# A change to a kernel

A Trainium2 kernel in raw Bass. Each change is traced through the code before it is run; then its result is given, and at the end why.

## The inputs

From the reference program:

~~~python
D_MODEL = 1024
BATCH = 1
SEQ = 512
DEPTH = 1
SSD_EXPAND = 2
D_INNER = SSD_EXPAND * D_MODEL
SSD_HEAD_DIM = 64
SSD_HEADS = D_INNER // SSD_HEAD_DIM
SSD_GROUPS = 8
SSD_STATE = 128
SSD_CONV = 5
SSD_CHUNK = 128
CONV_DIM = D_INNER + 2 * SSD_GROUPS * SSD_STATE
ATTN_HEAD_DIM = 64
ATTN_Q_HEADS = D_MODEL // ATTN_HEAD_DIM
ATTN_KV_HEADS = 4
ATTN_WIDTH = ATTN_Q_HEADS * ATTN_HEAD_DIM
KV_WIDTH = ATTN_KV_HEADS * ATTN_HEAD_DIM
WINDOW = 128
BLOCK = 128
N_BUCKETS = 32
MAX_DISTANCE = 128
D_FF = 4 * D_MODEL
EPS = 1e-6
IN_SPLITS = (D_INNER, CONV_DIM, 2 * SSD_HEADS, ATTN_WIDTH, KV_WIDTH, KV_WIDTH, 2 * D_MODEL)
N_IN = sum(IN_SPLITS)
N_MEM = 256
MIX_WIDTH = D_MODEL
M_HEADS = 4
M_WIDTH = MIX_WIDTH // 2
M_DV = M_WIDTH // M_HEADS
M_DK = M_DV // 2
CONV_K = 4
CHUNK = 64
F_BIAS_LO = 3.0
F_BIAS_HI = 6.0
A_HEADS = 4
A_DV = 128
A_WIDTH = A_HEADS * A_DV
Q_LORA = 256
KV_LORA = 128
NOPE_DIM = 128
ROPE_DIM = 64
A_QK = NOPE_DIM + ROPE_DIM
ROPE_THETA = 10000.0
X_HEADS = 4
def setup_inputs(seed=0):
    out = dict(first_inputs(seed))
    for name, value in second_inputs(seed + 1).items():
        if name != "x":
            out[name + "_2"] = value
    return out
def setup_inputs(seed=0):
    import zlib
    import numpy as np
    out = dict(_drawn_inputs(seed))
    spreads = {}
    factors = {'d_skip': 2.787,
     'attn_sink': 8.0,
     'norm_mix_g_2': 4.614,
     'conv_b_2': 7.895,
     'b_igate_2': 64.0,
     'm_out_g_2': 8.0,
     'cq_norm_g_2': 8.0,
     'ckv_norm_g_2': 6.325,
     'qk_norm_q_2': 8.0,
     'qk_norm_k_2': 8.0,
     'a_out_g_2': 7.409,
     'norm_x_g_2': 8.0,
     'norm_mem_g_2': 8.0,
     'xq_norm_g_2': 8.0,
     'xk_norm_g_2': 8.0,
     'norm_ffn_g_2': 4.51}
    for name, (base, spread) in spreads.items():
        noise = np.random.default_rng([zlib.crc32(name.encode()), seed]).standard_normal(out[name].shape)
        drawn = base * np.exp(spread * noise) if base else spread * noise
        out[name] = __import__('jax').numpy.asarray(drawn.astype(out[name].dtype))
    for name, factor in factors.items():
        out[name] = (out[name] * factor).astype(out[name].dtype)
    return out
~~~

## The kernel

This version passes the check below. Parts that the changes do not touch are left out, as marked.

~~~python
from contextlib import ExitStack
import numpy as np
import concourse.bass as bass
from concourse import mybir
F32 = mybir.dt.float32
F32R = mybir.dt.float32r
I32 = mybir.dt.int32
ALU = mybir.AluOpType
ACT = mybir.ActivationFunctionType
AX = mybir.AxisListType
P = 128
S = 512
T = S // P
# ... lines 14 to 17 left out
D_INNER, GROUPS, STATE, HEADS, HD = 2048, 8, 128, 32, 64
R = HEADS // GROUPS
# ... lines 20 to 38 left out
def build_program(nc, io, out):
    ctx = ExitStack()
    with ctx:
# ... lines 42 to 44 left out
        def sem(name):
            if name not in semaphores:
                semaphores[name] = ctx.enter_context(nc.semaphore(name))
            return semaphores[name]
# ... lines 49 to 53 left out
        with nc.sbuf_tensor("a_free_hi", [P, 16, S], F32) as a_free_hi, nc.sbuf_tensor("a_free_lo", [P, 16, S], F32) as a_free_lo:
# ... lines 55 to 59 left out
        banks = [ctx.enter_context(nc.psum_tensor(f"bank{i}", [P, 512], F32)) for i in range(8)]
# ... lines 61 to 71 left out
        small = sb("small", [P, 128])
# ... lines 73 to 76 left out
        def A(off, n):
            return arena[:, off:off + n]
# ... lines 79 to 156 left out
        def cols_act(act, first, last, bank):
            act.wait_ge(col_turned, 1 if first == 0 else 2)
            for i in range(first, last):
                n = col_tile_rows(i)
                act.activation(cols[:, i * P:i * P + n], bank[:, (i - first) * P:(i - first) * P + n], ACT.Copy)
# ... lines 162 to 238 left out
        L_gate_m = [Linear(1, DB, 256, [0, 128], column_panels(w_in2, 1024, 1))]
        L_ukv = Linear(1, 1, 1024, [0] * 2 * T, lambda i: rows_of(io["w_ukv_2"][0]))
        L_gate_m.append(Linear(1, DB, 256, [0, 128], column_panels(w_in2, 1280, 1)))
# ... lines 242 to 278 left out
        def dve_link(ins):
            steps["dve"] += 1
            ins.then_inc(dve_steps, 1)
            nc.vector.wait_ge(dve_steps, steps["dve"])
        def counted(semaphore, before):
            return lambda k: (semaphore, before + k + 1)
        def pe_panel(pe, L, i, j0, X, koff=0, ntok=S, only=None, ready=None, ks=None):
# ... lines 286 to 291 left out
            for j, off in enumerate(L.offs):
                if only is not None and j != only:
# ... lines 294 to 324 left out
        def pe_panel_with_root(pe, L, i):
            pe_panel(pe, L, i, i, h_x, only=0)
            root_sum_pe(pe)
            pe_panel(pe, L, i, i, h_x, only=1, ks=range(0, 4))
            root_row_pe(pe)
            pe_panel(pe, L, i, i, h_x, only=1, ks=range(4, DB))
        def pe_panel_tokens(pe, L, i, j0, X, only=None, width=None):
            xh, xl = X
            slot = (L.p0 + j0) % 2
            width = width or L.w
            pe.wait_ge(split_ready, L.p0 + i + 1)
            for j in range(T // 2):
                if only is not None and j != only:
                    continue
                blk = L.b0 + i * L.nb + j
                pe.wait_ge(acc_free, blk - 3)
                for t in range(2):
                    tok = slice((2 * j + t) * P, (2 * j + t + 1) * P)
                    for k in range(L.kb):
                        wh, wl = (w[:, slot, k * width:(k + 1) * width] for w in (w_hi, w_lo))
                        for n, (a, b) in enumerate(((xh, wh), (xl, wh), (xh, wl))):
                            mm = pe.matmul(banks[blk % 4][:, t * width:(t + 1) * width], a[:, k, tok], b,
                                           start=(k == 0 and n == 0), stop=(k == L.kb - 1 and n == 2))
                mm.then_inc(acc_ready, 1)
# ... lines 349 to 367 left out
        h_x = (h_hi, h_lo)
# ... lines 369 to 383 left out
        def act_to_features(act, dst, d0, nb, gain, tiles, ring=banks[4:8], first=0):
            for b in range(first, nb):
# ... lines 386 to 388 left out
                scale = gain(b) if gain else 1.0
                act.activation(dst[0][:, d0 + b, 0:tiles * P], ring[b % len(ring)][:, 0:tiles * P], ACT.Copy,
                               scale=scale).then_inc(tp_hi, 1)
        def dve_to_features(dve, dst, d0, nb, gain, tiles, ring=banks[4:8], first=0):
            for b in range(first, nb):
# ... lines 394 to 399 left out
                if gain:
                    ins = dve.scalar_tensor_tensor(lo, src, gain(b), hi, ALU.mult, ALU.subtract)
                else:
                    ins = dve.tensor_tensor(lo, src, hi, ALU.subtract)
# ... lines 404 to 407 left out
        ss, var, rstd = small[:, 0:16], small[:, 16:32], small[:, 32:48]
        def act_row_stats(act, pieces, n, landed=None):
            c = rs_n["act"]
            rs_n["act"] += 1
            for i, (src, scratch) in enumerate(pieces):
                if landed:
                    act.wait_ge(landed[i], 16)
                act.activation(scratch, src, ACT.Square, accum_out=ss[:, i:i + 1])
# ... lines 416 to 418 left out
        def dve_row_stats(dve, n, width, per=1):
# ... lines 420 to 422 left out
            src = ss[:, 0:n]
            if per > 1:
                dve_link(dve.tensor_reduce(var[:, 0:n], ss[:, 0:n * per].rearrange("p (n k) -> p n k", k=per), AX.X, ALU.add))
# ... lines 426 to 433 left out
        nx_sq, nx_acc, nx_sum, nx_root, nx_hi, nx_lo, nx_add = (sem(f"nx_{k}") for k in ("sq", "acc", "sum", "root", "hi", "lo", "add"))
# ... lines 435 to 440 left out
        nx_n = {k: 0 for k in ("sq", "acc", "sum", "root", "rooted", "hd")}
# ... lines 442 to 472 left out
        def root_act(act):
            nx_n["root"] += 1
            act.wait_ge(nx_sum, nx_n["root"])
            act.activation(nstat, banks[4][:, 0:T], ACT.Sqrt, scale=1.0 / D, bias=eps_col).then_inc(nx_root, 1)
# ... lines 477 to 488 left out
        NORM_ROW = {"mix2": a_free_lo[:, 14, :], "norm_x": A(3072, 512)}
        RROW = NORM_ROW["mix2"]
        def unscaled_act(act, gain, ready, dst=h_x, slow=False):
            for b in range(DB):
                act.wait_ge(*ready(b))
                act.activation(dst[0][:, b, :], xT[:, b, :], ACT.Copy, scale=colv(gain, b)).then_inc(nx_hi, 1)
# ... lines 495 to 501 left out
            else:
                nx_n["root"] += 1
        def unscaled_dve(dve, gain, b, dst=h_x):
            dve.wait_ge(nx_hi, nx_n["hd"] + 1)
            nx_n["hd"] += 1
            dve.scalar_tensor_tensor(dst[1][:, b, :], xT[:, b, :], colv(gain, b), dst[0][:, b, :].bitcast(F32), ALU.mult, ALU.subtract).then_inc(nx_lo, 1)
# ... lines 508 to 542 left out
        XSQUARE = a_free_hi[:, 0:8, :].rearrange("p (t b) s -> p t (b s)", t=T)
        x_landed = [sem(f"x_landed{t}") for t in range(T)]
        x_rstd, x_scaled = sem("x_rstd"), sem("x_scaled")
        def start_pe(pe):
            pe.wait_ge(x_scaled, T)
            for b in range(DB + 1):
                if b < DB:
                    pe_to_features(pe, XIN, T, b + 1, first=b)
                if b:
                    pe_panel(pe, L_dt, 0, 0, h_x, ready=counted(tp_free, 0), ks=range(b - 1, b))
# ... lines 553 to 555 left out
        def start_scale_act(act):
            act.wait_ge(x_rstd, 1)
            for t in range(2, T):
                act.activation(XIN[:, t, :], XIN[:, t, :], ACT.Copy, scale=rstd[:, t:t + 1]).then_inc(x_scaled, 1)
        def start_dve(dve):
# ... lines 561 to 565 left out
            dve_to_features(dve, h_x, 0, DB, gain_of("pre_mix"), T)
# ... lines 567 to 586 left out
        def act_evac(act, L, dst):
            for b in range(L.n * L.nb):
                act.wait_ge(acc_ready, L.b0 + b + 1)
                act.activation(dst(b), acc(L, b), ACT.Copy).then_inc(acc_free, 1)
# ... lines 591 to 595 left out
        CHD = A(o, 256).rearrange("p (n d h) -> p n d h", n=T, d=2); o += 256
# ... lines 597 to 617 left out
        def dt_stage_act(act):
            act.wait_ge(acc_ready, L_dt.b0 + 1)
            act.activation(dtT[0:64, :], acc(L_dt, 0, 0, 64), ACT.Copy).then_inc(acc_free, 1)
            act.activation(tmps[7][:, 0:64], colv("a_log", 0, 64), ACT.Exp).then_inc(dt_act, 1)
            act.wait_ge(dt_dve, 1)
            act.activation(tmps[2], tmps[1], ACT.Exp).then_inc(dt_act, 1)
# ... lines 624 to 626 left out
            act.activation(OUTD, banks[5][:, 0:256], ACT.Exp).then_inc(dt_act, 1)
            act.activation(STW, banks[5][:, 256:512], ACT.Exp).then_inc(dt_act, 1)
            total = banks[6][:, 0:256].rearrange("p (c d h) -> p c d h", c=T, d=2)
            act.activation(CHD[:, 1:3, 0, :], total[:, 1:3, 0, :], ACT.Exp)
            for n in (1, 2):
                act.activation(CHD[:, n, 1, :], total[:, chunk_of(1, n), 1, :], ACT.Exp)
# ... lines 633 to 641 left out
        def dt_stage_dve(dve):
# ... lines 643 to 660 left out
            dve.tensor_tensor(ADT_LO, ADT, rounded.bitcast(F32), ALU.subtract).then_inc(adt_split, 2)
# ... lines 662 to 677 left out
        last2 = [t[:, 14:16, :].rearrange("p b s -> p (b s)") for t in (a_free_hi, a_free_lo)]
# ... lines 679 to 694 left out
        def head(ap, d, c, g):
# ... lines 696 to 704 left out
        def conv_center_act(act, g, b):
# ... lines 706 to 708 left out
            act.activation(PB[g % 2][:, b, :], acc(L, j), ACT.Identity, scale=colv(f"conv_w{CONV // 2}", cb),
# ... lines 710 to 747 left out
        def tok_act(act, g, which):
            x_ = XTOK[g % 2]
            dsts = (btok, x_[:, :, 0:128], x_[:, :, 128:256])
            for n in which:
                b, bank = TOK[n]
                act.wait_ge(gt_ready, 3 * g + n + 1)
                act.activation(dsts[n], banks[bank][:].rearrange(t_f, t=T), ACT.Copy).then_inc(gt_done, 1)
# ... lines 755 to 776 left out
        def states_dve(dve, g):
            for n in range(3):
# ... lines 779 to 784 left out
                kept = CHD[:, n, :, g * R:(g + 1) * R].unsqueeze(3).broadcast_to([P, 2, R, HD])
                d_h_f = "p d (h f) -> p d h f"
                dve_link(dve.tensor_tensor(both_states(n).rearrange(d_h_f, h=R), both_states(n - 1).rearrange(d_h_f, h=R), kept, ALU.mult))
# ... lines 788 to 824 left out
        def chunk_act(act, g, c):
# ... lines 826 to 829 left out
            act.activation(EX, banks[4][:], ACT.Exp).then_inc(df_exp, 1)
# ... lines 831 to 886 left out
        gn_sum, gn_mean, gn_sqrt, gn_root = (sem(f"gn_{k}") for k in ("sum", "mean", "sqrt", "root"))
        def gnorm_act(act, g):
            act.wait_ge(y_done, 4 * g + 4)
            y, scratch = XTOK[g % 2], ZTOK[g % 2]
            for t in range(T):
                act.activation(scratch[:, t, :], y[:, t, :], ACT.Square, accum_out=ss[:, t:t + 1])
# ... lines 893 to 895 left out
            preload(act, ACT.Exp if g + 1 < GROUPS else ACT.Sigmoid)
            act.wait_ge(gn_root, g + 1)
            for t in range(T):
                ins = act.activation(y[:, t, :], y[:, t, :], ACT.Copy, scale=rstd[:, t:t + 1])
            ins.then_inc(rs_x, 1)
        def gnorm_dve(dve, g):
            dve.wait_ge(gn_sum, g + 1)
            dve.tensor_scalar(var[:, 0:T], ss[:, 0:T], 1.0 / 256, EPS, ALU.mult, ALU.add).then_inc(gn_mean, 1)
# ... lines 904 to 921 left out
        def ssd_block_pe(pe, g, b):
            if g < GROUPS:
                L, j = ssd_block(L_ssd[g], b)
                (pe_panel if b < 4 else pe_panel_tokens)(pe, L, 0, 0, h_x, only=j)
            else:
                pe_panel(pe, L_gate_ssd, b // 2, b // 2, h_x, only=b % 2)
# ... lines 928 to 948 left out
        HIGH_BY_ACT = list(range(L_ssd[1][1].p0, L_gate_ssd.p0)) + [L.p0 for L in (L_va, L_low, L_vb, *L_gate_m)]
        high_by_act = sem("high_by_act")
        def split_high_act(act, L, i=0):
# ... lines 952 to 954 left out
            act.activation(w_hi[:, slot, 0:size], raw[:, slot, 0:size], ACT.Copy).then_inc(high_by_act, 1)
        def ssd_stage_act(act):
# ... lines 957 to 962 left out
            for g in range(GROUPS):
# ... lines 964 to 968 left out
                preload(act, ACT.Sqrt if g else ACT.Exp)
                if g:
                    gnorm_act(act, g - 1)
                for c in range(T):
# ... lines 973 to 987 left out
                    if c + 1 < T:
                        preload(act, ACT.Exp)
# ... lines 990 to 1029 left out
        def ssd_out_act(act):
# ... lines 1031 to 1033 left out
            for b in range(DB):
                act.wait_ge(mt_ready, b + 1)
                act.activation(MEMT[:, b, :], banks[4 + b % 4][:, 0:N_MEM], ACT.Copy, scale=colv("norm_mem", b)).then_inc(mt_read, 1)
# ... lines 1037 to 1102 left out
        def attn_act(act, units, mem, hooks=None):
            n0 = at_base["act"]
            at_base["act"] += len(units)
            def probs(u):
# ... lines 1107 to 1111 left out
                act.activation(L, L, ACT.Exp, scale=-1.0, bias=stat[:, s:s + 1], accum_out=stat[:, s + 1:s + 2]).then_inc(at_p, 1)
            def copy(u):
# ... lines 1114 to 1118 left out
                act.activation(mem[1][n % 2][:, 0:w["n"]], turn_bank[:, 0:w["n"]], ACT.Copy).then_inc(at_c, 1)
# ... lines 1120 to 1125 left out
        def attn_dve(dve, units, mem, hooks=None):
            n0 = at_base["dve"]
            at_base["dve"] += len(units)
            def logits(u):
# ... lines 1130 to 1140 left out
                dve.tensor_tensor_reduce(L, score_bank[n % 2][:, 0:w["n"]], w["bias"], -w["scale"], w["low"], ALU.add, ALU.min,
# ... lines 1142 to 1168 left out
        def bias_act(act):
            act.wait_ge(br_ready, 1)
            act.activation(bias_row[0:16, :], banks[7][0:16, :], ACT.Copy, scale=8.0).then_inc(br_done, 1)
# ... lines 1172 to 1177 left out
        upper = [t[:, 8:16, :].rearrange("p b s -> p (b s)") for t in (a_free_hi, a_free_lo)]
# ... lines 1179 to 1189 left out
        def window_units():
            units = []
            for g in range(KV_HEADS):
                for r in range(REP):
                    h = g * REP + r
                    for n in range(T):
                        k0, k1 = max(0, n - 1) * P, min(T, n + 2) * P
                        j0 = k0 - (n - 1) * P
                        units.append(dict(
                            q=[(QS[g % 2][:, r, n * P:(n + 1) * P], KS[g % 2][:, part, k0:k1]) for part in range(2)],
                            n=k1 - k0, bias=BIAS[:, r, j0:j0 + k1 - k0], scale=HD ** -0.5, low=colv("neg_sink", h), sink=colv("neg_sink", h),
# ... lines 1201 to 1213 left out
        def window_pe(pe):
            pe_linear(pe, L_attn[0][0], h_x)
            pe_linear(pe, L_attn[0][1], h_x)
            window_v_pe(pe, 0)
            hooks = {}
            def parts(u, L, b=0):
                for n in range(DB // PART):
                    hooks[u + n] = [lambda n=n: pe_panel(pe, L, 0, 0, h_x, only=b, ks=range(n * PART, (n + 1) * PART))]
# ... lines 1222 to 1233 left out
            pe_panel(pe, L_gate_attn[DB - 1], 0, 0, h_x)
        def window_q_act(act, g, b):
            L = L_attn[g][0]
            act.wait_ge(acc_ready, L.b0 + b + 1)
            for i, rows in enumerate(HALVES):
                act.activation(QS[g % 2][rows, 2 * b + i, :], acc(L, b)[rows], ACT.Copy).then_inc(wq_hi, 1)
        def window_q_dve(dve, g, b):
# ... lines 1241 to 1243 left out
            for i, rows in enumerate(HALVES):
                q = QS[g % 2][:, 2 * b + i, :]
                ins = dve.tensor_tensor(q[HALVES[1 - i]], acc(L, b)[rows], q[rows].bitcast(F32), ALU.subtract)
            ins.then_inc(acc_free, 1)
        def window_kv_act(act, g):
            L = L_attn[g][1]
            act.wait_ge(acc_ready, L.b0 + 1)
            for rows in HALVES:
                act.activation(KS[g % 2][rows, 0, :], acc(L, 0, 0, 64), ACT.Copy)
            act.activation(VT[64:128, :], acc(L, 0, 64, 128), ACT.Copy).then_inc(wk_hi, 1)
        def window_k_dve(dve, g):
# ... lines 1255 to 1257 left out
            for rows in HALVES:
                ins = dve.tensor_tensor(KS[g % 2][rows, 1, :], acc(L, 0, 0, 64), KS[g % 2][0:64, 0, :].bitcast(F32), ALU.subtract)
            ins.then_inc(acc_free, 1)
        def window_v_act(act, g):
            L = L_attn[g][1]
            act.wait_ge(acc_ready, L.b0 + 2)
            act.activation(VTOK[g % 2], acc(L, 1)[:, 0:256].rearrange("p (t f) -> p t f", t=T), ACT.Copy).then_inc(acc_free, 1)
# ... lines 1265 to 1332 left out
        def mix_act(act):
            for b in range(DB):
                act.wait_ge(mixed, b + 1)
                act.activation(a_hi[:, 8 + b, :], YS[:, b, :], ACT.Copy).then_inc(mix_hi, 1)
# ... lines 1337 to 1343 left out
            for b in range(DB):
                act.wait_ge(acc_ready, L_o.b0 + b + 1)
                act.activation(YA[:, b, :], acc(L_o, b), ACT.Copy).then_inc(acc_free, 1)
# ... lines 1347 to 1349 left out
        def mix_dve(dve):
            def low(b):
                dve.wait_ge(mix_hi, b + 1)
                dve.tensor_tensor(a_lo[:, 8 + b, :], YS[:, b, :], a_hi[:, 8 + b, :].bitcast(F32), ALU.subtract).then_inc(mix_lo, 1)
# ... lines 1354 to 1372 left out
        def mlp_pe(pe, k):
            for half in range(2):
                L1, L2 = L_mlp[k][half]
                if half:
                    pe_linear(pe, L1, h_x)
                else:
                    pe_panel_rows(pe, L1, 0, h_x, normed(("pre_mlp", "ffn")[k]))
                    pe_panel_with_root(pe, L1, 1)
                    with pe.Fori(0, L1.n // 2 - 1) as i:
                        for j in range(2):
                            pe_panel(pe, L1, i * 2 + (2 + j), j, h_x)
# ... lines 1384 to 1386 left out
        def mlp_act(act, k):
            for half in range(2):
                L1, L2 = L_mlp[k][half]
                def high(b):
                    act.wait_ge(acc_free, L1.b0 + b + 1)
                    act.activation(a_hi[:, b, :], SQR[b % 2], ACT.Copy).then_inc(ml_hi, 1)
# ... lines 1393 to 1411 left out
        def mlp_dve(dve, k):
            for half in range(2):
                L1, L2 = L_mlp[k][half]
                n0 = 32 * k + 16 * half
                def low(b):
                    dve.wait_ge(ml_hi, n0 + b + 1)
                    dve.tensor_tensor(a_lo[:, b, :], SQR[b % 2], a_hi[:, b, :].bitcast(F32), ALU.subtract).then_inc(ml_lo, 1)
# ... lines 1419 to 1432 left out
                        dve.wait_ge(acc_ready, L2.b0 + b + 1)
                        dve.tensor_tensor(to[:, b, :], to[:, b, :], acc(L2, b), ALU.add).then_inc(acc_free, 1)
                        if k == 0 and b:
                            square_dve(dve, b - 1)
                    if k == 0:
                        square_dve(dve, DB - 1)
                        post_dve(dve, "post_mlp", "mix2")
        sp_hi, sp_lo = sem("sp_hi"), sem("sp_lo")
        sp_n = {"act": 0, "dve": 0}
        def split_act(act, src, d, n=S):
            sp_n["act"] += 1
            act.activation(a_hi[:, d, 0:n], src, ACT.Copy).then_inc(sp_hi, 1)
        def split_dve(dve, src, d, n=S):
            sp_n["dve"] += 1
            dve.wait_ge(sp_hi, sp_n["dve"])
            dve.tensor_tensor(a_lo[:, d, 0:n], src, a_hi[:, d, 0:n].bitcast(F32), ALU.subtract).then_inc(sp_lo, 1)
        def flat(t, b0, n):
            return t[:, b0:b0 + n, :].rearrange("p b s -> p (b s)")
        QM = A(0, 1024).rearrange("p (b s) -> p b s", b=2)
# ... lines 1452 to 1458 stand in the diff
        VM = A(4864, T * 5 * 129).rearrange("p (t h f) -> p t h f", t=T, h=5)
        OM = A(7444, 2048).rearrange("p (t f) -> p t f", t=T)
        CONV_IN = [a_free_hi[:, b, :] for b in (13, 14, 5, 6)]
        GCOL = small[:, 72:88].rearrange("p (t h) -> p t h", t=T)
        NCOL = small[:, 88:104].rearrange("p (t h) -> p t h", t=T)
        EOFF = (0, 512, 896, 1152)
        EWS = [EW, flat(a_free_hi, 8, 3)]
        MDIAG, MMASK = [a_free_lo[:, 8, :], a_free_lo[:, 9, :]], a_free_lo[:, 10, 0:P]
        OM_RING = banks[0:4]
        SINP, SINM, COS = (A(9748 + 128 * i, 128).rearrange("p (t f) -> p t f", t=T) for i in range(3))
        AQ, BQ = (a_free_hi[:, 11, 256 * i:256 * (i + 1)].rearrange("p (t f) -> p t f", t=T) for i in range(2))
        AK, BK = (w.rearrange("p (t f) -> p t f", t=T) for w in (A(4096, 256), a_free_hi[:, 4, 0:256]))
        CQT = A(7444, 1024).rearrange("p (t f) -> p t f", t=T)
        CKT = A(8468, 768).rearrange("p (t f) -> p t f", t=T)
        KX = a_free_hi[:, 15, 0:256].rearrange("p (t f) -> p t f", t=T)
        KR2 = a_free_hi[:, 12, :].rearrange("p (t f) -> p t f", t=T)
        TURNED = [A(o, 256).rearrange("p (h f) -> p h f", h=A_HEADS) for o in (4096, 9492)]
        QT = [flat(t, 0, 3)[:, 768 * i:768 * (i + 1)] for t in (a_free_hi, a_free_lo) for i in range(2)]
        RT = [A(3072 + 256 * t, 256) for t in range(T)]
        KT = [RING[0], RING[1], a_free_lo[:, 3, :], a_free_hi[:, 15, :]]
        SQUARES = [a_free_hi[:, 3, :], a_free_hi[:, 12, :]]
        K_SQUARES = [a_free_hi[:, b, 256 * i:256 * (i + 1)].rearrange("p (h f) -> p h f", h=2) for b in (3, 12) for i in range(2)]
        VL = flat(a_free_lo, 11, 4).rearrange("p (h t f) -> p h t f", h=A_HEADS, t=T)
        QN, KN = a_free_hi[:, 4:8, :], a_free_lo[:, 4:8, :]
        QR, KR = a_free_hi[:, 13:15, :], a_free_lo[:, 15, :]
        OA = A(0, 2048).rearrange("p (t f) -> p t f", t=T)
# ... lines 1485 to 1491 stand in the diff
        def rope_tables_dve(dve):
            a, k, c = (A(2048 + 128 * i, 128) for i in range(3))
            pos = A(2432, T)
            t_f = "p (t f) -> p t f"
            two_pi = 2 * np.pi
            c1 = 6.28125
            c2 = float(np.float32(np.floor((two_pi - c1) * 2 ** 21) / 2 ** 21))
            c3 = float(two_pi - c1 - c2)
            dve.wait_ge(pos_loaded, 16 * T)
            dve_link(dve.tensor_copy(pos, colv("pos", 0, T).bitcast(I32)))
            dve_link(dve.tensor_tensor(a.rearrange(t_f, t=T), pos.unsqueeze(2).broadcast_to([P, T, 32]),
                                       colv("inv", 0, 32).unsqueeze(1).broadcast_to([P, T, 32]), ALU.mult))
            dve_link(dve.tensor_scalar(k, a, float(1 / two_pi), 12582912.0, ALU.mult, ALU.add))
            dve_link(dve.tensor_scalar(k, k, -12582912.0, None, ALU.add))
            for part in (c1, c2, c3):
                dve_link(dve.scalar_tensor_tensor(a, k, -part, a, ALU.mult, ALU.add))
            lim = 3.1415925
            dve_link(dve.tensor_scalar(c, a, float(np.pi / 2), None, ALU.add))
            dve_link(dve.tensor_scalar(k, c, float(np.pi), float(-two_pi), ALU.is_gt, ALU.mult))
# ... lines 1511 to 1514 left out
        def rope_tables_act(act):
            act.wait_ge(lt["ang"], 1)
            k, c = A(2176, 128), A(2304, 128)
            for dst, src, sign in ((SINM, k, -1.0), (SINP, k, 1.0), (COS, c, 1.0)):
                act.activation(dst.rearrange("p t f -> p (t f)"), src, ACT.Sin, scale=sign).then_inc(lt["sin"], 1)
# ... lines 1520 to 1537 left out
        def conv_dve2(dve):
# ... lines 1539 to 1541 left out
            for b in range(5):
                if b < 4:
# ... lines 1544 to 1556 left out
                    ins.then_inc(ml["conv"], 1)
                if b:
                    dve.wait_ge(ml["uc"], b)
                    split_dve(dve, RING[(b - 1) % 2], b - 1)
        def conv_act2(act, b):
            act.wait_ge(ml["conv"], b + 1)
            act.activation(RING[b % 2], RING[b % 2], ACT.Silu).then_inc(ml["uc"], 1)
            act.wait_ge(ml["uc"], b + 1)
            split_act(act, RING[b % 2], b)
        def gates_in_act(act):
            act.wait_ge(acc_ready, L_if.b0 + 1)
            act.activation(GATE_ROWS, acc(L_if, 0, 0, 2 * M_HEADS), ACT.Copy).then_inc(acc_free, 1)
        def gates_dve(dve):
            r2, e, u, lnu, d1, m, lf = GATE_PARTS
            f = GATES[:, :, M_HEADS:2 * M_HEADS]
            dve.wait_ge(ml["gates"], 1)
            for t in range(T):
                ins = dve.scalar_tensor_tensor(GATES[:, t, :], banks[4][:, 8 * t:8 * t + 8], nstat[:, t:t + 1], colv("if_bias", 0, 8), ALU.mult, ALU.add)
            dve_link(ins)
            dve.scalar_tensor_tensor(r2, f, -1.0, f, ALU.mult, ALU.min).then_inc(ml["dve"], 1)
            dve.wait_ge(ml["act"], 1)
            dve.tensor_scalar(u, e, 1.0, None, ALU.add).then_inc(ml["dve"], 1)
            dve.wait_ge(ml["dve"], 2)
            dve.wait_ge(ml["act"], 2)
            softplus_tail(dve, e, u, lnu, d1, m, e)
# ... lines 1582 to 1591 stand in the diff
            dve.drain().then_inc(ml["dve"], 1)
        def gates_act(act):
            r2, e, u, lnu = GATE_PARTS[0:4]
            act.wait_ge(ml["dve"], 1)
            act.activation(e, r2, ACT.Exp).then_inc(ml["act"], 1)
            act.wait_ge(ml["dve"], 2)
            act.activation(lnu, u, ACT.Ln).then_inc(ml["act"], 1)
        def tokens_act(act, L, i, dst, func=ACT.Copy, width=None, only=None):
            width = width or L.w
            for j in range(T // 2):
                if only is not None and j != only:
                    continue
                act.wait_ge(acc_ready, L.b0 + i * L.nb + j + 1)
                for t in range(2):
                    row = 2 * j + t
                    out_ = dst(row)
                    src = acc(L, i * L.nb + j)[:, t * width:(t + 1) * width]
                    if len(out_.shape) == 3:
                        src = src.rearrange("p (h f) -> p h f", h=out_.shape[1])
                    ins = act.activation(out_, src, func, scale=nstat[:, row:row + 1])
                ins.then_inc(acc_free, 1)
        def cq_act(act, j):
            tokens_act(act, L_cq, 0, lambda t: CQT[:, t, :], only=j)
        def ckv_act(act, j):
            tokens_act(act, L_low, 0, lambda t: CKT[:, t, :], width=LOW_W, only=j)
        def low_rank_squares_act(act, parts):
            unused = flat(a_free_hi, 4, 4)
            for c, n, src in parts:
                for t in range(T):
                    w = 128 * (c + t)
                    act.activation(unused[:, w:w + n] if c else a_free_lo[:, 4 + t, 0:n], src[:, t, :], ACT.Square, accum_out=lstat[:, c + t:c + t + 1])
        def low_rank_root_act(act):
            act.drain().then_inc(lt["ss"], 1)
            act.wait_ge(lt["ss"], 1)
            for c, n in ((0, 256), (4, 128), (8, 64)):
                ins = act.activation(lstat[:, c:c + T], lstat[:, c:c + T], ACT.Sqrt, scale=1.0 / n, bias=eps_col)
            ins.then_inc(lt["root"], 1)
        def low_rank_scale_act(act):
            act.wait_ge(lt["inverse"], 1)
            for t in range(T):
                act.activation(CQT[:, t, :], CQT[:, t, :], ACT.Copy, scale=lstat[:, t:t + 1])
            for t in range(T):
                ins = act.activation(CKT[:, t, 0:128], CKT[:, t, 0:128], ACT.Copy, scale=lstat[:, 4 + t:5 + t])
            ins.then_inc(lt["low"], 1)
        def low_rank_dve(dve):
            dve.wait_ge(lt["root"], 1)
# ... lines 1638 to 1642 left out
        def q_block_act(act, i):
# ... lines 1644 to 1646 left out
            act.activation(QT[t][:, j * 384:(j + 1) * 384], bank, ACT.Copy)
# ... lines 1648 to 1650 left out
        def q_root_act(act, t):
            act.wait_ge(lt["red"], 2 * t + 2)
            c = 12 + 8 * t
            act.activation(lstat[:, c:c + 4], lstat[:, c:c + 4], ACT.Sqrt, scale=1.0 / NOPE, bias=eps_col)
            act.activation(lstat[:, c + 4:c + 8], lstat[:, c + 4:c + 8], ACT.Sqrt, scale=1.0 / ROPE, bias=eps_col).then_inc(lt["root"], 1)
# ... lines 1656 to 1662 left out
        def q_norm_dve(dve, t):
            c = 12 + 8 * t
            q = QT[t].rearrange("p (h f) -> p h f", h=A_HEADS)
            dve.wait_ge(lt["root"], t + 2)
# ... lines 1667 to 1671 left out
        def k_block_act(act, i):
# ... lines 1673 to 1675 left out
            act.activation(KT[t][:, j * 256:(j + 1) * 256].rearrange("p (h f) -> p h f", h=2), kv[:, :, 0:NOPE], ACT.Copy)
            act.activation(VL[:, 2 * j:2 * j + 2, t, :], kv[:, :, NOPE:256], ACT.Copy)
# ... lines 1678 to 1684 left out
        def k_root_act(act):
            act.wait_ge(lt["red"], 4 * T)
            act.activation(lstat[:, 44:60], lstat[:, 44:60], ACT.Sqrt, scale=1.0 / NOPE, bias=eps_col).then_inc(lt["root"], 1)
        def k_norm_dve(dve):
            dve.wait_ge(lt["root"], T + 2)
# ... lines 1690 to 1696 left out
        def turn_pe(pe, f):
            if f >= 4:
                pe.wait_ge(lt["kept"], 6 if 6 <= f < 9 else f - 2 if f == 9 else f - 3)
            bank = turned_bank(f)
            if f < 4:
                pe.wait_ge(lt["qn"], f + 1)
                parts = [(h * P, QT[f][:, h * A_QK:h * A_QK + NOPE]) for h in range(A_HEADS)]
            elif f < 6:
                first = 2 * (f - 4)
                pe.wait_ge(lt["qn"], first + 2)
                parts = [(c * 256 + n * P, RT[first + n][:, c * P:(c + 1) * P]) for c in range(2) for n in range(2)]
            else:
                pe.wait_ge(lt["kn"], f - 5)
                parts = [(h * P, KT[f - 6][:, h * P:(h + 1) * P]) for h in range(A_HEADS)]
            for c, part in parts:
                mm = pe.transpose(bank[:, c:c + P], part, ident[:])
            mm.then_inc(lt["turn"], 1)
        def turned_act(act, f):
            act.wait_ge(lt["turn"], f + 1)
            bank = turned_bank(f)
            if 4 <= f < 6:
                first = 256 * (f - 4)
                act.activation(QR[:, :, first:first + 256], bank[:].rearrange("p (c s) -> p c s", c=2), ACT.Copy).then_inc(lt["kept"], 1)
            else:
                dst, gain, t = (QN, "qn", f) if f < 4 else (KN, "kn", f - 6)
                act.activation(dst[:, :, t * P:(t + 1) * P], bank[:].rearrange("p (h f) -> p h f", h=A_HEADS), ACT.Copy,
                               scale=colv(gain)).then_inc(lt["kept"], 1)
# ... lines 1724 to 1734 left out
        def mlstm_pe(pe):
            pe_panel_rows(pe, L_u, 0, h_x, normed("mix2"))
            pe_panel_with_root(pe, L_u, 1)
            pe_panel_tokens(pe, L_cq, 0, 0, h_x)
            pe_panel_tokens(pe, L_va, 0, 0, h_x)
            pe_panel_tokens(pe, L_low, 0, 0, h_x, width=LOW_W)
# ... lines 1741 to 1748 left out
            pe_panel_tokens(pe, L_vb, 0, 0, h_x)
            pe_panel(pe, L_if, 0, 0, h_x)
# ... lines 1751 to 1754 left out
            pe.wait_ge(lt["kr"], 1)
            for t in range(T):
                mm = pe.transpose(banks[7][:, t * P:(t + 1) * P], KR2[:, t, :], ident[:])
            mm.then_inc(lt["kr"], 1)
            pe.wait_ge(acc_free, L_if.b0 + 1)
            pe.wait_ge(tp_free, low + 1)
            for t in range(T):
                mm = pe.transpose(banks[4][:, 8 * t:8 * t + 8], GATE_ROWS[:, t * P:(t + 1) * P], ident[0:8, 0:8])
            mm.then_inc(ml["gates"], 1)
            pe.wait_ge(split_ready, L_uq.p0 + 1)
            pe.wait_ge(tp_free, low + 3)
            for i in range(2 * T):
                up_pe(pe, L_uq, i, 8, 384)
            pe.wait_ge(ml["dve"], 3)
            for bank, part in ((banks[5], GATE_PARTS[6]), (banks[6], GATES[:, :, 0:M_HEADS])):
                for t in range(T):
                    mm = pe.transpose(bank[0:M_HEADS, t * P:(t + 1) * P], part[:, t, :], ident[:])
            mm.then_inc(ml["rows"], 1)
            pe_panel_tokens(pe, L_gate_m[0], 0, 0, h_x)
# ... lines 1774 to 1790 stand in the diff
            for h in range(M_HEADS):
                p0 = 64 * (h % 2)
                for bs in range(T):
                    u = 4 * h + bs
                    n = S - bs * P
                    if u >= 2:
                        pe.wait_ge(ml["w"], u - 1)
                    pe.matmul(banks[u % 2][:, 0:n], KM[p0:p0 + 64, h // 2, bs * P:(bs + 1) * P], QM[p0:p0 + 64, h // 2, bs * P:S],
                              start=True, stop=True).then_inc(ml["qk"], 1)
                if h + 1 < M_HEADS:
                    mlstm_bc_pe(pe, h + 1)
                else:
                    pe.wait_ge(ml["exp"], 4 * M_HEADS)
                if h == 0:
                    pe.wait_ge(lt["kept"], 10)
                for bj in range(T):
                    u = 4 * h + bj
                    pe.wait_ge(ml["w"], u + 1)
                    if h:
# ... lines 1810 to 1813 left out
                    mm.then_inc(ml["num"], 1)
        def mlstm_bc_pe(pe, h):
            if h:
                pe.wait_ge(ml["exp"], 4 * h)
            else:
                pe.wait_ge(lt["kept"], 4)
            pe.matmul(banks[7][:], ident[0:4, h:h + 1].broadcast_to([4, P]), ROW[1], start=True, stop=True).then_inc(ml["bc"], 1)
        def mlstm_arg_dve(dve, h):
            dve.wait_ge(ml["bc"], h + 1)
            blocks = "p (t f) -> p t f"
            dve.tensor_tensor(MDIAG[h % 2].rearrange(blocks, t=T), banks[7][:].rearrange(blocks, t=T),
                              MMASK.unsqueeze(1).broadcast_to([P, T, P]), ALU.add).then_inc(ml["arg"], 1)
        def mlstm_exp_act(act, h):
            act.wait_ge(ml["arg"], h + 1)
            if h >= 2:
                act.wait_ge(ml["num"], 4 * (h - 1))
            for bs in range(T):
                c, n, g = EOFF[bs], S - bs * P, GCOL[:, bs, h:h + 1]
                ins = act.activation(EWS[h % 2][:, c:c + P], MDIAG[h % 2][:, bs * P:(bs + 1) * P], ACT.Exp, bias=g)
                if n > P:
                    ins = act.activation(EWS[h % 2][:, c + P:c + n], banks[7][:, (bs + 1) * P:S], ACT.Exp, bias=g)
                ins.then_inc(ml["exp"], 1)
        def mlstm_act(act):
# ... lines 1837 to 1844 left out
            for j in range(2):
                tokens_act(act, L_va, 0, lambda t: VM[:, t, 1:3, 0:128], only=j)
# ... lines 1847 to 1852 left out
            for h in range(M_HEADS):
                act.wait_ge(acc_ready, L_low.b0 + T // 2 + h + 1)
                p0 = 64 * (h % 2)
                act.activation(QM[p0:p0 + 64, h // 2, :], acc(L_low, T // 2 + h, 0, 64), ACT.Copy)
                act.activation(KM[p0:p0 + 64, h // 2, :], acc(L_low, T // 2 + h, 64, P), ACT.Copy).then_inc(acc_free, 1)
            low_rank_squares_act(act, [(4, 128, CKT[:, :, 0:128]), (8, 64, CKT[:, :, 128:192])])
            low_rank_root_act(act)
            tokens_act(act, L_vb, 0, lambda t: VM[:, t, 3:5, 0:128], only=0)
            low_rank_scale_act(act)
            tokens_act(act, L_vb, 0, lambda t: VM[:, t, 3:5, 0:128], only=1)
            gates_in_act(act)
            act_to_features(act, a_x, 8, 2, lambda b: colv("cq", b), T, banks[4:6])
            act_to_features(act, a_x, 10, 1, lambda b: colv("ckv"), T, banks[6:7])
            act.wait_ge(lt["kr"], 2)
            act.activation(KR, banks[7][:], ACT.Copy)
            split_high_act(act, L_gate_m[0])
            for i in range(2 * T):
                q_block_act(act, i)
                if i == 1:
                    gates_act(act)
# ... lines 1873 to 1892 stand in the diff
            for f in range(6, 10):
                turned_act(act, f)
            for h in range(M_HEADS):
                if h + 1 < M_HEADS:
                    mlstm_exp_act(act, h + 1)
                else:
                    preload(act, ACT.Sqrt)
                for bj in range(T):
                    u = 4 * h + bj
                    act.wait_ge(ml["out"], u + 1)
                    act.activation(a_free_hi[:, h, bj * P:(bj + 1) * P], VM[:, bj, h, 0:128], ACT.Square, accum_out=ss[:, u:u + 1])
            act.drain().then_inc(ml["ss"], 1)
            act.wait_ge(ml["ss"], 1)
            act.activation(rstd[:, 0:16], ss[:, 0:16], ACT.Sqrt, scale=1.0 / M_DV, bias=eps_col).then_inc(ml["root"], 1)
        def mlstm_dve(dve):
            ones_v = VM[:, :, :, 128:129]
            dve.memset(ones_v, 1.0)
            conv_dve2(dve)
# ... lines 1911 to 1925 stand in the diff
            for h in range(M_HEADS):
                for bs in range(T):
                    u = 4 * h + bs
                    n = S - bs * P
                    E = EWS[h % 2][:, EOFF[bs]:EOFF[bs] + n]
                    dve.wait_ge(ml["exp"], u + 1)
                    dve.wait_ge(ml["qk"], u + 1)
                    dve.scalar_tensor_tensor(E, banks[u % 2][:, 0:n], M_DK ** -0.5, E, ALU.mult, ALU.mult).then_inc(ml["w"], 1)
                if h + 1 < M_HEADS:
                    mlstm_arg_dve(dve, h + 1)
                total, size, inverse = (stat[:, 4 * i:4 * i + 4] for i in range(3))
                for bj in range(T):
                    dve.wait_ge(ml["num"], 4 * h + bj + 1)
                    ins = dve.tensor_copy(total[:, bj:bj + 1], banks[2 + bj][:, 128:129])
                dve_link(ins)
                dve_link(dve.scalar_tensor_tensor(size, total, -1.0, total, ALU.mult, ALU.max))
                dve_link(dve.tensor_tensor(size, size, NCOL[:, :, h], ALU.max))
                dve_link(dve.reciprocal(inverse, size))
                for bj in range(T):
                    dve.tensor_scalar(VM[:, bj, h, 0:128], banks[2 + bj][:, 0:128], inverse[:, bj:bj + 1], None, ALU.mult).then_inc(ml["out"], 1)
        def heads_gate_dve(dve, h):
            if h == 0:
                dve.wait_ge(ml["root"], 1)
# ... lines 1949 to 1953 left out
            ins.then_inc(ml["head"], 1)
        def latent_units():
            units = []
            for h in range(A_HEADS):
                rows = slice(64 * (h % 2), 64 * (h % 2) + 64)
                for n in range(T):
                    nk = (n + 1) * P
                    sl = slice(n * P, (n + 1) * P)
                    units.append(dict(q=[(QN[:, h, sl], KN[:, h, 0:nk]), (QR[rows, h // 2, sl], KR[rows, 0:nk])], n=nk,
                                      bias=cmask[:, (3 - n) * P:S], scale=A_QK ** -0.5, low=3e38, sink=None, loaded=None,
                                      v=[VL[:, h, kb, :] for kb in range(n + 1)], out=OA[:, n, h * P:(h + 1) * P],
                                      square=(a_free_hi[:, 15, 0:P], ss[:, 4 * h + n:4 * h + n + 1])))
            return units
        HEAD_AT = {"scale": 2, "turn": 4, "hi": 5, "lo": 6}
        def latent_pe(pe):
            first = tp_n["pe"]
            hooks = {HEAD_AT["turn"] + h: [lambda h=h: pe_to_features(pe, OM, T, h + 1, OM_RING, counted(ml["head"], 0), first=h)] for h in range(4)}
# ... lines 1971 to 1973 left out
            for b in range(4):
                pe_panel(pe, L_out2, b // 2, b // 2, a_x, only=b % 2, ks=range(0, 4))
# ... lines 1976 to 1978 left out
        def latent_act(act):
            act.dma_start(MEMB, mem_dram.ap()).then_inc(mem_loaded, 16)
            preload(act, ACT.Exp)
# ... lines 1982 to 1986 left out
        def latent_dve(dve):
            gain = gain_of("m_out")
            hooks = {}
            for h in range(4):
                hooks.setdefault(HEAD_AT["scale"] + h, []).append(lambda h=h: heads_gate_dve(dve, h))
# ... lines 1992 to 2001 left out
        def heads_norm_dve(dve, o_, inv_width):
# ... lines 2003 to 2005 left out
            dve.tensor_scalar(var[:, 0:16], ss[:, 0:16], inv_width, EPS, ALU.mult, ALU.add).then_inc(rs_var, 1)
# ... lines 2007 to 2013 left out
        def memory_pool(pool):
            memory = MEMB.rearrange("p (b s) -> p b s", b=DB)
            pool.wait_ge(mem_loaded, 16)
            pool.wait_ge(acc_ready, L_gate_m[1].b0 + 2)
            pool.tensor_tensor(h_hi[:, :, 0:N_MEM], memory, one[:].unsqueeze(2).broadcast_to([P, DB, N_MEM]), ALU.mult).then_inc(mem_hi, 1)
            pool.wait_ge(mem_hi, 1)
            pool.tensor_tensor(h_lo[:, :, 0:N_MEM], memory, h_hi[:, :, 0:N_MEM].bitcast(F32), ALU.subtract).then_inc(mem_lo, 1)
# ... lines 2021 to 2035 left out
        def scale_dve(dve, n, outs, p0=0, tiles=T):
            dve.wait_ge(la["row"], n + 1)
            for rows, gain in outs:
                ins = dve.scalar_tensor_tensor(rows, rows, gain, ROW_RING[n % 3][p0:P, 0:tiles * P], ALU.mult, ALU.mult)
# ... lines 2040 to 2051 left out
        def cross_units():
            return [dict(q=[(XQ[:, h, n * P:(n + 1) * P], XK[:, h, :])], n=N_MEM, bias=cmask[:, 0:N_MEM], scale=X_HD ** -0.5, low=3e38,
                         sink=None, loaded=None, v=[XV[:, kb, h * P:(h + 1) * P] for kb in range(X_TILES)], out=XO[:, n, h * P:(h + 1) * P])
                    for h in range(X_HEADS) for n in range(T)]
        def cross_pe(pe):
            for b in range(4):
                pe_panel(pe, L_out2, b // 2, b // 2, a_x, only=b % 2, ks=range(4, DB), ready=counted(tp_free, tp_n["pe"] - 4 - 4))
# ... lines 2059 to 2061 left out
            for i in range(L_kvx.n):
                pe_panel(pe, L_kvx, i, i, h_x, ntok=N_MEM)
# ... lines 2064 to 2089 left out
        def kvx_act(act, b):
            act.wait_ge(acc_ready, L_kvx.b0 + b + 1)
            dst = XK[:, b, :] if b < X_HEADS else XVT[:, b - X_HEADS, :]
            act.activation(dst, acc(L_kvx, b, 0, P, N_MEM), ACT.Copy).then_inc(acc_free, 1)
        def cross_act(act):
# ... lines 2095 to 2098 left out
            act.wait_ge(nx_inverse, nx_n["root"])
# ... lines 2100 to 2105 left out
            for b in range(4):
                act.wait_ge(xa_v, b + 1)
                act.activation(XV[:, :, b * P:(b + 1) * P], banks[5 + b % 2][:, 0:N_MEM].rearrange("p (t f) -> p t f", t=X_TILES),
                               ACT.Copy).then_inc(xa_vt, 1)
            act.wait_ge(la["sum"], 2 * X_HEADS)
            act.activation(lstat[:, 0:cross_cols], SUM_BANK[:, 0:cross_cols], ACT.Sqrt, scale=1.0 / X_HD, bias=eps_col).then_inc(la["root"], 1)
            preload(act, ACT.Exp)
            attn_act(act, cross_units(), XMEM)
            act_to_features(act, a_x, 0, 4, None, T)
        def cross_dve(dve):
# ... lines 2116 to 2120 left out
            dve.wait_ge(la["root"], 1)
# ... lines 2122 to 2168 left out
        def _(pool):
# ... lines 2170 to 2194 left out
            def split(idx, slot, size, landed, free):
# ... lines 2196 to 2208 left out
                for k in range(PIECES):
# ... lines 2210 to 2212 left out
                    ins = pool.tensor_tensor(w_lo[:, slot, part], raw[:, slot, part], w_hi[:, slot, part].bitcast(F32), ALU.subtract)
# ... lines 2214 to 2233 left out
        def _(act):
# ... lines 2235 to 2243 left out
            act_to_features(act, h_x, 0, DB, gain_of("pre_mix"), T)
# ... lines 2245 to 2267 left out
        def _(dve):
# ... lines 2269 to 2283 left out
            residual_dve(dve, L_ox, h_x, "ffn")
# ... lines 2285 to 2338 left out
~~~

## The check

Each version is built for the chip and then run in the instruction-level simulator with its race detector on. The run must end, and the outputs must be finite and agree with the reference within bounds. A version can fail by a data race, a semaphore race, a deadlock, NaN or inf, wrong values, a read of memory that it has not written, or a refusal by the build. The simulator fills memory that was never written with NaN and refuses most reads of bytes that still belong to an earlier tile. The race detector takes semaphore waits and drains, with what follows from them, as order. Queue order serves between TensorE's matmuls and transposes, except in the row-tile case below; on another engine it does not order a compute instruction's write after an earlier compute instruction's read, whatever the distance. It also counts as data races, when nothing orders them, two engines on one PSUM bank and 32-partition quadrant, reads included; two matmuls from different row tiles of one tiling mode into one bank and quadrant; and two Pool instructions in which different Q7 cores both read or both write the same 16 partitions, the cores being counted from each operand's start partition. A wait on an engine's compute instruction covers its earlier compute instructions. Most reads of SBUF or PSUM bytes last written under another tensor's name are refused, padding included.

## Change 1, to the kernel above

~~~diff
--- before.py
+++ after.py
@@ -1452,7 +1452,7 @@
         KM = A(1024, 1024).rearrange("p (b s) -> p b s", b=2)
         RING = [A(2048, 512), A(2560, 512)]
         EW = A(3072, 1280)
-        ROW = [r[0:4, :] for r in (a_free_hi[:, 13, :], A(4352, 512), a_free_hi[:, 14, :], a_free_hi[:, 7, :])]
+        ROW = [r[0:4, :] for r in (a_free_lo[:, 8, :], A(4352, 512), a_free_lo[:, 9, :], a_free_hi[:, 8, :])]
         GATE_ROWS = a_free_hi[0:2 * M_HEADS, 13, :]
         GATES = A(9236, 32).rearrange("p (t g) -> p t g", t=T)
         GATE_PARTS = [A(9268 + 16 * i, 16).rearrange("p (t h) -> p t h", t=T) for i in range(7)]
@@ -1485,7 +1485,7 @@
         free6 = [t[:, b, :] for t in (a_free_hi, a_free_lo) for b in (8, 9, 10)]
         AMEM = free6[0:4], free6[4:6]
         MEMB = A(2048, 2048)
-        ml = {k: sem("ms_" + k) for k in ("gates", "rows", "conv", "uc", "qk", "act", "dve", "pe", "arg", "exp", "w", "num", "out", "bc", "head", "ss", "root")}
+        ml = {k: sem("ms_" + k) for k in ("gates", "rows", "rows_in", "conv", "uc", "qk", "act", "dve", "pe", "arg", "exp", "w", "num", "out", "bc", "head", "ss", "root")}
         lt = {k: sem("lt_" + k) for k in ("ang", "sin", "table", "ss", "root", "inverse", "low", "kr", "red", "qn", "k", "kn", "turn", "kept")}
         la = {k: sem("la_" + k) for k in ("sq", "sum", "root", "inverse", "row", "out")}
         SUM_BANK, ROW_RING = banks[4], banks[5:8]
@@ -1582,10 +1582,10 @@
             dve.scalar_tensor_tensor(lf, f, 0.0, e, ALU.min, ALU.subtract).then_inc(ml["dve"], 1)
         def gate_rows_dve(dve):
             r2, r3, r4, r5 = ROW
-            dve.wait_ge(ml["rows"], 1)
+            dve.wait_ge(ml["rows_in"], 1)
             zero = cmask[0:4, 0:1].broadcast_to([4, S])
-            dve_link(dve.tensor_tensor_scan(r4, banks[5][0:4, :], zero, 0.0, ALU.add, ALU.add))
-            dve_link(dve.tensor_tensor(r2, banks[6][0:4, :], r4, ALU.subtract))
+            dve_link(dve.tensor_tensor_scan(r4, r5, zero, 0.0, ALU.add, ALU.add))
+            dve_link(dve.tensor_tensor(r2, r2, r4, ALU.subtract))
             dve_link(dve.tensor_tensor_scan(r3, r2, r2, 0.0, ALU.max, ALU.max))
             dve_link(dve.tensor_tensor(r5, r4, r3, ALU.add))
             dve_link(dve.tensor_scalar(r3, r3, -1.0, None, ALU.mult))
@@ -1774,17 +1774,19 @@
             pe.wait_ge(split_ready, L_ukv.p0 + 1)
             for i in range(2 * T):
                 up_pe(pe, L_ukv, i, 10, 512)
-            pe.wait_ge(ml["act"], 3)
-            for r, c in ((0, 0), (2, 16)):
+            pe.wait_ge(ml["rows_in"], 1)
+            for f in range(6):
+                turn_pe(pe, f)
+            pe_panel_tokens(pe, L_gate_m[1], 0, 0, h_x, only=0)
+            pe.wait_ge(lt["kept"], 6)
+            pe.wait_ge(ml["dve"], 4)
+            for r, c in ((0, 0), (3, 16)):
                 for t in range(T):
                     mm = pe.transpose(banks[6][:, c + t * 4:c + t * 4 + 4], ROW[r][:, t * P:(t + 1) * P], ident[0:4, 0:4])
             mm.then_inc(ml["pe"], 1)
-            pe.wait_ge(ml["act"], 4)
-            for f in range(6):
-                turn_pe(pe, f)
-            pe_panel_tokens(pe, L_gate_m[1], 0, 0, h_x, only=0)
             mlstm_bc_pe(pe, 0)
             pe_panel_tokens(pe, L_gate_m[1], 0, 0, h_x, only=1)
+            pe.wait_ge(ml["act"], 3)
             for f in range(6, 10):
                 turn_pe(pe, f)
             pe.wait_ge(acc_free, L_gate_m[1].b0 + 2)
@@ -1873,20 +1875,21 @@
                 if i >= 3 and i % 2:
                     q_root_act(act, (i - 3) // 2)
             q_root_act(act, T - 1)
+            act.wait_ge(ml["rows"], 1)
+            act.activation(ROW[3], banks[5][0:4, :], ACT.Copy)
+            act.activation(ROW[0], banks[6][0:4, :], ACT.Copy).then_inc(ml["rows_in"], 1)
             tokens_act(act, L_gate_m[0], 0, lambda t: OM[:, t, 0:256], ACT.Sigmoid)
             split_high_act(act, L_gate_m[1])
-            act.wait_ge(ml["dve"], 4)
-            act.activation(ROW[2], ROW[3], ACT.Exp, scale=-1.0).then_inc(ml["act"], 1)
             for i in range(2 * T):
                 k_block_act(act, i)
-            act.wait_ge(ml["pe"], 1)
-            act.activation(GCOL, banks[6][:, 0:16].rearrange("p (t h) -> p t h", t=T), ACT.Copy)
-            act.activation(NCOL, banks[6][:, 16:32].rearrange("p (t h) -> p t h", t=T), ACT.Copy).then_inc(ml["act"], 1)
             for f in range(6):
                 turned_act(act, f)
             k_root_act(act)
             tokens_act(act, L_gate_m[1], 0, lambda t: OM[:, t, 256:512], ACT.Sigmoid, only=0)
             preload(act, ACT.Exp)
+            act.wait_ge(ml["pe"], 1)
+            act.activation(GCOL, banks[6][:, 0:16].rearrange("p (t h) -> p t h", t=T), ACT.Copy)
+            act.activation(NCOL, banks[6][:, 16:32].rearrange("p (t h) -> p t h", t=T), ACT.Exp, scale=-1.0).then_inc(ml["act"], 1)
             mlstm_exp_act(act, 0)
             tokens_act(act, L_gate_m[1], 0, lambda t: OM[:, t, 256:512], ACT.Sigmoid, only=1)
             preload(act, ACT.Exp)
@@ -1911,15 +1914,16 @@
             low_rank_dve(dve)
             dve_to_features(dve, a_x, 8, 2, lambda b: colv("cq", b), T, banks[4:6])
             dve_to_features(dve, a_x, 10, 1, lambda b: colv("ckv"), T, banks[6:7])
-            gates_dve(dve)
             for i in range(2 * T):
                 q_sums_dve(dve, i)
+                if i == 1:
+                    gates_dve(dve)
                 if i >= 3 and i % 2:
                     q_norm_dve(dve, (i - 3) // 2)
             q_norm_dve(dve, T - 1)
-            gate_rows_dve(dve)
             for i in range(2 * T):
                 k_sums_dve(dve, i)
+            gate_rows_dve(dve)
             k_norm_dve(dve)
             dve_link(dve.tensor_scalar(MMASK, m_gt[:].bitcast(F32), NEG, None, ALU.mult))
             mlstm_arg_dve(dve, 0)
~~~

### Trace

**Step 1. The hunks.**
- ROW moves: ROW[0] to `a_free_lo` block 8, ROW[2] to `a_free_lo` block 9, ROW[3] to `a_free_hi` block 8. ROW[1] stays at A(4352,512).
- `ml` gains semaphore "rows_in".
- `gate_rows_dve` waits for rows_in and reads ROW[3] and ROW[0] instead of banks 5 and 6.
- PE: after `up_pe(L_ukv)` come a rows_in wait, turns 0-5, gate panel 0, waits for kept 6 and dve 4, transposes of ROW[0] and ROW[3] into bank 6, bc 0, gate panel 1, a wait for act 3, then turns 6-9.
- ACT copies banks 5 and 6 into ROW. The SBUF Exp of ROW[3] goes. GCOL and NCOL move to just before `mlstm_exp_act(act, 0)`, and NCOL becomes an Exp out of PSUM.
- DVE: `gates_dve` moves after `q_sums_dve(1)`, and `gate_rows_dve` after the k_sums loop.

**Step 2. Are the new ROW bytes free when ACT writes them?** The cq features use a_x blocks 8 and 9, which `up_pe(pe, L_uq, i, 8, 384)` reads. PE raises `ml["rows"]` after those eight calls, and ACT waits for rows 1 before writing ROW[3] and ROW[0]. DVE writes ROW[2] only after rows_in 1. L_ukv starts at block 10 with kb=1, so it misses blocks 8 and 9. That closes the overwrite. Every ROW is written under its own view before it is read.

**Step 3. Later users of the same bytes.** MDIAG[0] is `a_free_lo` block 8. `mlstm_arg_dve(0)` writes it after bc 1, and the transposes of ROW[0] stand before bc 0 on PE. MDIAG[1] is block 9, which is ROW[2]; its readers are DVE instructions under `dve_link`. EWS[1] covers `a_free_hi` block 8, and ACT writes it in `mlstm_exp_act(1)` after arg 2, past the transpose of ROW[3]. EW ends at 3072+1280 = 4352, where ROW[1] begins. No overlap is left open.

**Step 4. Arithmetic of `gate_rows_dve`.** Bank 5 (lf) goes to ROW[3] = r5, and bank 6 (input gate) to ROW[0] = r2. The scan reads r5 into r4; r2 = r2 - r4; r3 is the running maximum; r5 = r4 + r3 is written long after its read, with links between. All operands start at partition 0 in SBUF, which is legal. The old code transposed exp(-r5); the new one transposes r5 and applies Exp with scale -1.0, giving the same NCOL. Values hold.

**Step 5. Semaphore counts.** `ml["dve"]`: 1, 2 and 3 in `gates_dve`, 4 at the drain; PE waits for 3 and 4. `ml["act"]`: 1 and 2 in `gates_act`, 3 at NCOL; the only later wait is for 3. rows_in goes to 1, and both waits ask for 1. These counts agree.

**Step 6. Does the new order deadlock?** ACT runs q_block 0 and 1, then `gates_act`; DVE runs q_sums 0 and 1, then `gates_dve`. They meet on dve 1, act 1, dve 2, act 2. PE's rows need dve 3. ACT's ROW copies need only rows. DVE's `gate_rows_dve` needs rows_in, which ACT raises before the k blocks. PE's kept 6 needs turned_act 0-5, none of which needs dve 4. ACT's pe 1 needs dve 4, which comes before `k_norm_dve` and its root wait. No cycle shows. The bodies of `q_sums_dve` and `k_block_act` are partly left out.

**Step 7. PSUM banks.** `turned_bank` is left out; the waits (f=4 needs kept 1, f=5 kept 2) suggest four banks, 4-7. Bank 4's gates are read by DVE before dve 3, on which rows and then rows_in rest. Banks 5 and 6 are read by ACT before rows_in, and the KR copy out of bank 7 is earlier on ACT. The ROW transposes into bank 6 follow `pe.wait_ge(lt["kept"], 6)`, so all six turned copies are done. Turns 6-9 follow `pe.wait_ge(ml["act"], 3)`, so GCOL and NCOL have been read out of bank 6. bc 0 into bank 7 follows kept 6. `up_pe`'s banks are not printed, though L_ukv's list of 2*T offsets points to the accumulator ring.

**Step 8. What did the removed act waits order?** The old PE code had `pe.wait_ge(ml["act"], 4)` ahead of turns 0-5 and of `mlstm_bc_pe(pe, 0)`. Act 4 was raised by the NCOL copy, which follows the GCOL copy. So the old chain was GCOL written, act 4, bc 1 on PE, arg 1 on DVE, `act.wait_ge(ml["arg"], 1)`, then the exponentials with `bias=g`, where g is `GCOL[:, bs, h:h + 1]`. It came back to ACT through two other engines.

**Step 9. Is that chain still there?** New ACT order: wait pe 1; GCOL copy, no increment; NCOL Exp, act 3; `mlstm_exp_act(act, 0)`, wait arg 1; Exp with bias GCOL[:, 0, 0:1]. Arg 1 rests on bc 1. Before bc 0, PE waits for rows_in 1, kept 6, dve 4 and kept 4, all satisfied by instructions earlier than the GCOL copy. `pe.wait_ge(ml["act"], 3)` stands after bc 0 and after gate panel 1. PE can issue bc 0 right after the transposes, and DVE can raise arg 1 while ACT is still in the GCOL copy. Then arg 1 says nothing about GCOL.

**Step 10. Does ACT's own queue close it?** A strict FIFO orders issue, not visibility. The Trainium skill's VectorE page records that, with no semaphore between two consecutive instructions, a ScalarE accumulator output used as the next instruction's `scale` is read stale. Its measurements let one intervening DVE op remove the DVE case, and the NCOL Exp does intervene here, but the detector takes waits and drains as order. ACT elsewhere protects such reads: `conv_act2` waits for its own uc increment before `split_act` reads RING, and `low_rank_root_act` drains and waits. Here neither a drain nor a wait for act 3 stands on ACT between the write and the bias read, and the `preload` is before the write. The read after write is unordered.

**Step 11. NCOL.** DVE reads it after num. The `ml["num"]` matmuls come after PE's wait for act 3, so this one is ordered. For later heads, GCOL is also ordered, since PE's progress past act 3 feeds arg 2.

**Step 12. Weighing.** Moved buffers, banks, counts and cross-engine order hold on the printed lines. The one break is GCOL: ACT writes it and head 0's exponentials read it as bias on the same engine, with the old round trip through PE removed. The forecast is a data race reported on GCOL in `small`. The remaining doubt is whether the detector flags a read after a write on one engine with an instruction between.

Verdict before the run: it fails with a data race (chance of passing: 21 in 100).

### Result

The version failed with a data race.

~~~text
RaceCondition: Single-core race (core 0)
READ(small) without proper synchronization with prior op WRITE(small) which is Activation instruction #818, but this READ is only synchronized with Activation instructions through #814.
Prior Instruction I-4435 : ACT Activation wait:S[ms_pe]>=1 out=[dt.float32@small_set+72:[[128, 128], [1, 16]]] in=[dt.float32@bank6_set:[[512, 128], [1, 16]], 0, 1, 0] func=ActivationFunctionType.Copy 
Current Instruction I-4438 : ACT Activation wait:S[ms_arg]>=1 out=[dt.float32@arena_set+3072:[[10240, 128], [1, 128]]] in=[dt.float32@a_free_lo_set+4096:[[8192, 128], [1, 128]], dt.float32@small_set+72:[[128, 128], [1, 1]], 1, 0] func=ActivationFunctionType.Exp 
~~~

## Trying a fix

Steps 9 and 10 found this. I-4435 is the GCOL copy, `small` column 72, ACT write #818. I-4438 is head 0's first exponential, reading it as bias. Its `ms_arg` wait synchronises ACT only through #814. ACT needs its own wait for act 3 between them.

~~~diff
--- before.py
+++ after.py
@@ -1891,4 +1891,5 @@
             act.activation(GCOL, banks[6][:, 0:16].rearrange("p (t h) -> p t h", t=T), ACT.Copy)
             act.activation(NCOL, banks[6][:, 16:32].rearrange("p (t h) -> p t h", t=T), ACT.Exp, scale=-1.0).then_inc(ml["act"], 1)
+            act.wait_ge(ml["act"], 3)
             mlstm_exp_act(act, 0)
             tokens_act(act, L_gate_m[1], 0, lambda t: OM[:, t, 256:512], ACT.Sigmoid, only=1)
~~~

The NCOL Exp raises `ml["act"]` to 3, and a wait on it also covers the earlier GCOL copy, so every bias read is ordered. The increment stands ahead of the wait on ACT, so no deadlock or count changes. The remaining risk is a second fault hidden behind this one, in the moved ROW buffers, the banks or a left-out body; the printed orders checked in steps 2 to 7 support a pass. Chance of passing: 87 in 100.

The patched version passed the check.

The run confirms that one wait on ACT ends the reported race, and that no second fault showed in the moved ROW buffers, banks or counts; the patched version was not run on a chip. This cures the fault and keeps the whole change. The wait need not stand on ACT: on the printed lines, `pe.wait_ge(ml["act"], 3)` moved ahead of `mlstm_bc_pe(pe, 0)` would restore the old round trip, since act 3 needs only PE work that comes before bc 0. That version was not run.

## Why change 1 failed

The deciding rule, from the stated check, is that waits and drains order a read after a write, and ACT's queue does not. Before the change, PE's wait for act 4 ahead of bc 0 carried GCOL's completion back to ACT.

On a chip the outcome is unclear: the Trainium skill's VectorE page measures stale ScalarE `scale` operands but says that one intervening DVE op removes the effect, and here an ACT instruction intervenes.

The trace in hindsight. Steps 8 to 10 decided it, and they hold. Step 9 lists PE's waits only; DVE's root wait in `k_norm_dve`, ahead of arg 1, likely explains why the message's order ends at #814, four ACT instructions before the copy. The result settles step 12's doubt: the detector flags this read although the NCOL Exp intervenes. Step 7 rested on the unprinted `turned_bank` and `up_pe` banks, and steps 2 and 6 on partly unprinted bodies; the patched version shows that the check finds no fault there.

To carry over. When a wait on one engine is moved past an instruction whose semaphore returns to the producer, check whether that round trip was also what ordered the producer's own later read, such as an ACT `bias` column written by ACT.
